# A change to a kernel

A Trainium2 kernel in Tile. Each change is traced through the code before it is run; then its result is given, and at the end why.

## The inputs

From the reference program:

~~~python
D_MODEL = 1024
BATCH = 1
SEQ = 256
DEPTH = 2
HEAD_DIM = 64
CONV_CH = 512
CONV_K = 3
FOX_HEADS = 8
FOX_WIDTH = FOX_HEADS * HEAD_DIM
EVEN_IN = 3 * CONV_CH + 3 * FOX_WIDTH + FOX_HEADS
Q_BLOCK = 128
NSA_GROUPS = 4
NSA_HPG = 4
NSA_HEADS = NSA_GROUPS * NSA_HPG
NSA_WIDTH = NSA_HEADS * HEAD_DIM
NSA_KV = NSA_GROUPS * HEAD_DIM
CMP_LEN = 32
CMP_STRIDE = 16
SLC_LEN = 64
SLC_TOPN = 16
WINDOW = 512
SLC_QCHUNK = 16
ODD_IN = NSA_WIDTH + 6 * NSA_KV + 3 * NSA_HEADS
REL_BUCKETS = 32
REL_MAX_DIST = 128
PEER_HEADS = 8
PEER_NKEYS = 128
PEER_EXPERTS = PEER_NKEYS * PEER_NKEYS
PEER_QDIM = 128
PEER_TOPK = 16
PEER_CHUNK = 128
N_EVEN = (DEPTH + 1) // 2
N_ODD = DEPTH // 2
EPS = 1e-6
NEG_INF = -1e30
FORCE_SCORE = 1e6
N_HEADS = D_MODEL // HEAD_DIM
SWA_Q_HEADS = N_HEADS // 2
SWA_KV_HEADS = max(1, SWA_Q_HEADS // 4)
MOBA_HEADS = N_HEADS - SWA_Q_HEADS
SWA_WIDTH = SWA_Q_HEADS * HEAD_DIM
SWA_KV_WIDTH = SWA_KV_HEADS * HEAD_DIM
MOBA_WIDTH = MOBA_HEADS * HEAD_DIM
def setup_inputs(seed=0):
    out = dict(first_inputs(seed))
    for name, value in second_inputs(seed + 1).items():
        if name != "x":
            out[name + "_2"] = value
    return out
def setup_inputs(seed=0):
    import zlib
    import numpy as np
    out = dict(_drawn_inputs(seed))
    spreads = {}
    factors = {'ada_b': 3.166,
     'even_q_g': 8.0,
     'even_k_g': 8.0,
     'odd_b_gate': 48.79,
     'odd_q_g': 8.0,
     'odd_k_g': 8.0,
     'odd_cmp_pos': 4.393,
     'ada_b_2': 2.764,
     'mix_b_in_2': 5.7,
     'attn_sinks_2': 4.736,
     'group_gain_2': 8.207,
     'rel_table': 4.234}
    for name, (base, spread) in spreads.items():
        noise = np.random.default_rng([zlib.crc32(name.encode()), seed]).standard_normal(out[name].shape)
        drawn = base * np.exp(spread * noise) if base else spread * noise
        out[name] = jnp.asarray(drawn.astype(out[name].dtype))
    for name, factor in factors.items():
        out[name] = (out[name] * factor).astype(out[name].dtype)
    return out
~~~

## The kernel

This version passes the check below. Parts that the changes do not touch are left out, as marked.

~~~python
import math
from contextlib import ExitStack
import numpy as np
import concourse.bass as bass
import concourse.tile as tile
from concourse import mybir
F32 = mybir.dt.float32
F32R = mybir.dt.float32r
U32 = mybir.dt.uint32
AF = mybir.ActivationFunctionType
ALU = mybir.AluOpType
AX = mybir.AxisListType
PSUM = bass.MemoryType.PSUM
DRAM = bass.MemoryType.DRAM
T = 256
D = 1024
KD = 8
NFF = 22
NCMP = 15
# ... lines 20 to 22 left out
def _nt(w):
    k, n = w.shape[0] // 128, w.shape[1] // 128
    return w.reshape(k, 128, n, 128).transpose(2, 1, 0, 3).reshape(n, 128, k * 128)
# ... lines 26 to 29 left out
def _rows2(w):
    return w.reshape(4, 2, 128, 512).transpose(0, 2, 1, 3).reshape(4, 128, 1024)
# ... lines 32 to 36 left out
    return np.concatenate([out, np.zeros((6, 128, 64), w.dtype)], axis=2)
# ... lines 38 to 40 left out
def _swa_perm():
    heads = [h for j in range(4) for h in (j, 4 + j)]
    return np.concatenate([np.arange(h * 64, h * 64 + 64) for h in heads])
def _nsa_perm():
    heads = [h for a in range(2) for j in range(4) for h in ((2 * a) * 4 + j, (2 * a + 1) * 4 + j)]
    return np.concatenate([np.arange(h * 64, h * 64 + 64) for h in heads])
def weight_tiles(i):
    out = []
    w = i["even_w_in"][0]
# ... lines 50 to 56 stand in the diff
    for layer in range(2):
        if layer == 1:
# ... lines 59 to 61 left out
            out += [_nt(np.concatenate([kc, vc, ks, kw], axis=1)),
                    _nt(_padcols(w[:, 2560:2608], 128)),
                    _rows2(np.concatenate([vs, vw], axis=1)),
                    _nt(w[:, :1024][:, pm]), _nt(i["odd_w_out"][0][pm])]
        out.append(_nt(i["peer_w_q"][layer]))
        out.append(i["peer_u"][layer].reshape(128, 128, 8, 128).transpose(0, 3, 2, 1).reshape(128, 128, 1024))
        out.append(i["peer_v"][layer].reshape(128, 128, 1024))
    sp = _swa_perm()
    for layer in range(2):
        for half in range(2):
            if half == 1:
# ... lines 73 to 79 stand in the diff
            u = _nt(i["ffn_w_up_2"][layer, half])
            out.append(np.stack([g, u], axis=1).reshape(2 * NFF, 128, 1024))
            out.append(_down(i["ffn_w_down_2"][layer, half]))
    return np.concatenate(out, axis=0)
def ada_tiles(i):
    a = [i["ada_w"][x].T.reshape(48, 128, 1024) for x in range(2)]
    a += [i["ada_w_2"][x].T.reshape(72, 128, 1024) for x in range(2)]
    return np.concatenate(a, axis=0)
def _cols(v):
    return np.ascontiguousarray(v.reshape(-1, 128).T)
class Cat:
    def __init__(self):
        self.parts, self.at, self.n = [], {}, 0
    def add(self, name, a):
        full = np.zeros((128, a.shape[1]), np.float32)
        full[:a.shape[0]] = a
        self.parts.append(full)
        self.at[name] = (self.n, self.n + a.shape[1])
        self.n += a.shape[1]
    def array(self):
        return np.concatenate(self.parts, axis=1)
def params(i):
# ... lines 102 to 108 left out
    c.add("even_qk", np.concatenate([dup(i["even_q_g"][0]), dup(i["even_k_g"][0])], axis=1))
    c.add("odd_qk", np.concatenate([dup(i["odd_q_g"][0])] + [dup(i["odd_k_g"][0, x]) for x in range(3)], axis=1))
# ... lines 111 to 113 left out
    c.add("b_f", bf)
    c.add("b_gate", i["odd_b_gate"][0][:, None])
# ... lines 116 to 122 stand in the diff
    return c
def key_rows(i):
    kb = np.zeros((2, 128, 256), np.float32)
    for x in range(2):
        kb[x, :64, :128] = i["peer_keys"][x, 0].T
        kb[x, 64:, 128:] = i["peer_keys"][x, 1].T
    return kb
# ... lines 130 to 163 left out
    id8 = np.zeros((128, 8), np.float32)
# ... lines 165 to 180 left out
class Prog:
    def __init__(self, tc, ctx, A, at, out, stop=None):
        self.tc, self.nc, self.ctx, self.A, self.at, self.out = tc, tc.nc, ctx, A, at, out
# ... lines 184 to 192 left out
        pt = lambda shape, name, dt=F32: self.pers.tile(shape, dt, name=name)
# ... lines 194 to 201 left out
        ada = list(range(8, 16)) + list(range(0, 8)) + list(range(16, 48))
        rest = list(range(48, 240))
        self.seq += [("a", x) for x in ada[:16]]
        ada = ada[16:]
        nw = at["nw"]
        every = {}
        for base in (33 + 8, 33 + 264 + 29 + 8):
            for n in range(256):
# ... lines 210 to 216 stand in the diff
                    if q:
                        self.seq.append(("a", q.pop(0)))
                        break
        assert not ada and not rest
        self.n_loaded = 0
        self.n_done = 0
        self.raws = {}
        self.w_ready = {}
# ... lines 225 to 230 stand in the diff
        return self.con[:rows, a:b]
    def p(self, name, rows=128):
        a, b = self.at["prm"].at[name]
        return self.prm[:rows, a:b]
    def _load(self):
        if self.n_loaded >= len(self.seq):
            return
        kind, x = self.seq[self.n_loaded]
        r = self.rawp.tile([128, 1024], F32, name="raw")
# ... lines 240 to 242 left out
    def _step(self):
# ... lines 244 to 246 left out
        kind, x = self.seq[self.n_done]
# ... lines 248 to 281 left out
    def pieces(self, width):
        n = 1024 // width
        while True:
            hi, lo = self.wtile()
            for j in range(n):
                s = slice(j * width, (j + 1) * width)
                yield hi[:, s], lo[:, s]
    def mm3(self, o, w, r, first, last, **k):
        nc = self.nc
# ... lines 291 to 296 stand in the diff
        blocks = blocks or self.pieces(128)
        n = n0
        if group == 2 and nk == 8:
            ps = [self.mmp.tile([128, 512], F32, name="mm") for _ in range(2)]
            w = [self.wtile(), self.wtile(look=1)]
            for k in range(nk):
# ... lines 303 to 308 stand in the diff
            yield
        while n < n1:
# ... lines 311 to 316 stand in the diff
    def rows_linear(self, width, nk, evac):
        blocks = self.pieces(width)
        ps = [self.mmp.tile([128, 512], F32, name="mm") for _ in range(2)]
        for k in range(nk):
            w = next(blocks)
            for t in range(2):
                s = slice(t * 128, t * 128 + 128)
                hh, hl = self.hhi[:, k, s], self.hlo[:, k, s]
                o = ps[t][:, :width]
                self.nc.tensor.matmul(o, hh, w[0], start=(k == 0), stop=False)
                self.nc.tensor.matmul(o, hh, w[1], start=False, stop=False)
                self.nc.tensor.matmul(o, hl, w[0], start=False, stop=(k == nk - 1))
            if k % 2 == 1 and k < nk - 1:
                yield
        for t in range(2):
            evac(t, ps[t][:, :width])
        yield
    def stat_add(self, st, sq, first, last):
        for t in range(2):
# ... lines 336 to 345 stand in the diff
        self.nc.vector.reciprocal(r2, r)
        return r2
    def spread(self, r):
        rb = self.mmp.tile([128, 512], F32, name="mm")
        for t in range(2):
            self.nc.tensor.matmul(rb[:, t * 128:(t + 1) * 128], r[:, t:t + 1].to_broadcast([128, 128]),
                                  self.c("ident"), start=True, stop=True)
        return rb[:, :T]
    def new_stat(self):
        st = self.stp.tile([128, 512], F32, name="st")
        return st
    def x_stats(self):
        self.st = self.new_stat()
# ... lines 359 to 363 left out
    def modulate(self, pool, a, b):
        nc = self.nc
        rb = self.spread(self.stat_rows(pool, self.st[:, :2], D))
# ... lines 367 to 381 left out
    def use_mod(self, block, layer, m):
        col, a = self.mod(block, layer, m)
# ... lines 384 to 391 left out
    def scale_col(self, block, layer, m, gain, out):
        s = self.use_mod(block, layer, m)
        self.nc.vector.scalar_tensor_tensor(out, s, 1.0, gain, op0=ALU.add, op1=ALU.mult)
        return out
    def split(self, hi, lo, full):
        self.nc.scalar.activation(hi, full, AF.Copy)
        self.nc.vector.tensor_tensor(lo, full, hi, ALU.subtract)
    def attn_pools(self, ctx):
# ... lines 400 to 408 stand in the diff
        for t in range(2):
            w = 128 * (t + 1)
            s = self.scp.tile([128, 2, 256], F32, name="sc")
            nc.tensor.matmul(s[:, :, :w], q[:, t * 128:(t + 1) * 128], kbd[:, :, :w], start=True, stop=more is None)
# ... lines 413 to 418 left out
        mn = ap.tile([128, 4], F32, name="mn")
        for t in range(2):
            for hd in range(2):
                a, b = (0, 128) if t == 0 else (128, 384)
                nc.vector.tensor_tensor_reduce(out=X[:, hd, a:b], in0=S[t][:, hd, :b - a],
                                               in1=bias[hd][:, 256 - (b - a):], op0=ALU.add, op1=ALU.min,
                                               scale=1.0, scalar=3.0e38, accum_out=mn[:, t * 2 + hd:t * 2 + hd + 1])
# ... lines 426 to 428 left out
        sm = ap.tile([128, 4], F32, name="sm")
# ... lines 430 to 454 left out
        t0 = self.ptp.tile([128, 512], F32, name="pt")
        for hd in range(2):
            nc.tensor.transpose(t0[:, hd * 128:(hd + 1) * 128], X[:, hd, 0:128], self.c("ident"))
        t1 = self.ptp.tile([128, 512], F32, name="pt")
# ... lines 459 to 466 left out
    def pv(self, o, parts):
        nc = self.nc
        for hd in range(2):
            for t in range(2):
                dst = o[hd * 64:(hd + 1) * 64, t * 128:(t + 1) * 128]
                mms = []
                for kind, a, b in parts:
                    if kind == "pt":
                        for k in range(t + 1):
                            j = 0 if t == 0 else 1 + k
                            mms.append((b(hd, k), a[:, hd, j * 128:(j + 1) * 128]))
                    else:
                        mms.append((a(hd), b(hd, t)))
                for n, (l, r) in enumerate(mms):
                    nc.tensor.matmul(dst, l, r, start=(n == 0), stop=(n == len(mms) - 1))
    @staticmethod
    def run(gen):
# ... lines 484 to 498 stand in the diff
                        next(side)
                    except StopIteration:
                        b = False
    @staticmethod
    def pipeline(gens, depth):
        live = []
        gens = list(gens)
        while gens or live:
            if gens and len(live) < depth:
                live.append(gens.pop(0))
            for g in list(live):
                try:
                    next(g)
                except StopIteration:
# ... lines 513 to 531 stand in the diff
        self.load_c("c")
# ... lines 533 to 539 stand in the diff
                self.check(f"mix{layer}")
                self.peer(layer)
# ... lines 542 to 555 left out
    def setup(self):
        nc, tc = self.nc, self.tc
        self.rvec = self.dram.tile([32, 128, 384], F32, name="rvec")
        self.biasC = self.dram.tile([128, 2, 16, NCMP], F32, name="biasC")
        with tc.tile_pool(name="su", bufs=1) as su, tc.tile_pool(name="sup", bufs=2, space=PSUM) as sup:
            cat, cap = self.at["scon"], self.at["sprm"]
            sc = su.tile([33, cat.n], F32, name="scon")
            nc.scalar.dma_start(sc, self.A["scon"][:33])
            tb = su.tile([33, 32], F32, name="tab")
# ... lines 565 to 577 stand in the diff
                pc = ps[:, :16 * NCMP].rearrange("p (n h) -> p n h", n=NCMP)
                for n in range(NCMP):
                    nc.tensor.matmul(pc[:, n], oc[:, t, n], tb[:, 0:16], start=True, stop=True)
                bc = su.tile([128, 16, NCMP], F32, name="bc", bufs=2)
                nc.scalar.activation(bc, pc.rearrange("p n h -> p h n"), AF.Copy, scale=-1.0)
                nc.scalar.dma_start(self.biasC[:, t], bc)
    def load_bias(self, pool, first, n, name):
# ... lines 585 to 589 left out
    def residual(self, pool, gate, stats=True):
        def evac(n, ps):
# ... lines 592 to 595 left out
        return evac
    def fox(self):
        nc, tc = self.nc, self.tc
        with ExitStack() as ctx:
            fp = ctx.enter_context(tc.tile_pool(name="fox", bufs=1, reuse_waits="tile"))
            self.attn_pools(ctx)
            ap = self.ap
# ... lines 603 to 608 stand in the diff
            qk = fp.tile([128, 4, T], F32, name="qT")
            kf = fp.tile([128, 4, T], F32, name="kT")
            kbd = [fp.tile([128, 2, T], F32, name=f"kbd{n}") for n in range(4)]
            for n in range(4):
                nc.gpsimd.memset(kbd[n], 0.0)
            st = self.new_stat()
            stv = st[:, :64].rearrange("p (t c) -> p t c", t=2)
# ... lines 616 to 672 stand in the diff
            cv = self.p("conv")
            hold = {}
            u = fp.tile([128, T + 2], F32, name="cu")
            nc.gpsimd.memset(u[:, 0:2], 0.0)
            def evac_conv(n, ps):
                c, w = divmod(n, 3)
# ... lines 679 to 681 left out
                elif w == 1:
                    nc.vector.tensor_tensor(u[:, 2:], ps, hold["cc"], ALU.mult)
                    y = fp.tile([128, T], F32, name="cy")
                    nc.vector.tensor_scalar(y, u[:, 2:], cv[:, 3 * c + 2:3 * c + 3], None, op0=ALU.mult)
                    for i in range(2):
                        nc.vector.scalar_tensor_tensor(y, u[:, i:i + T], cv[:, 3 * c + i:3 * c + i + 1], y,
                                                       op0=ALU.mult, op1=ALU.add)
                    hold["y"] = y
                else:
                    y = hold["y"]
# ... lines 692 to 698 stand in the diff
            self.next_mod = (self.scale_col(0, 0, 4, self.p("norm_g")[:, 8:16], self.dA[:, 8:16]),
                             self.use_mod(0, 0, 3))
            self.modulate(fp, *self.next_mod)
    def nsa(self):
        nc, tc = self.nc, self.tc
        with ExitStack() as ctx:
            fp = ctx.enter_context(tc.tile_pool(name="nsa", bufs=1, reuse_waits="tile"))
# ... lines 706 to 709 left out
            bias = self.load_bias(fp, 0, 16, "bias")
            biasC = fp.tile([128, 2, 16, NCMP], F32, name="biasCs")
# ... lines 712 to 715 left out
            g4 = self.p("odd_qk")
            nq = fp.tile([128, 1], F32, name="nq")
# ... lines 718 to 720 left out
            kf = fp.tile([128, 4, T], F32, name="kf")
# ... lines 722 to 724 left out
            st = self.new_stat()
            stv = st[:, :64].rearrange("p (t c) -> p t c", t=2)
# ... lines 727 to 737 left out
            rr = fp.tile([128, 2, 32], F32, name="rrs")
            rs = fp.tile([128, 2, 32], F32, name="rs")
            def rstd(a, b):
                nc.scalar.activation(rs[:, :, a:b], stv[:, :, a:b], AF.Sqrt, bias=self.c("eps"), scale=1.0 / 64)
                for t in range(2):
                    nc.vector.reciprocal(rr[:, t, a:b], rs[:, t, a:b])
            gT = fp.tile([128, T], F32, name="gT")
            nc.gpsimd.memset(gT, 0.0)
# ... lines 746 to 758 stand in the diff
                nc.tensor.transpose(pg[:, t * 128:(t + 1) * 128], gT[:, t * 128:(t + 1) * 128], self.c("ident"))
            for t in range(2):
                nc.vector.tensor_copy(gates[:, t].rearrange("p h b -> p (h b)"), pg[:, t * 128:t * 128 + 48])
            v = fp.tile([128, 2, 512], F32, name="v")
# ... lines 763 to 808 stand in the diff
                hb = [bias[:, (2 * a + s) * 4 + j] for s in range(2)]
# ... lines 810 to 823 stand in the diff
            self.next_mod = (self.scale_col(0, 1, 4, self.p("norm_g")[:, 24:32], self.dA[:, 24:32]),
                             self.use_mod(0, 1, 3))
            self.modulate(fp, *self.next_mod)
    def compress(self, fp, cpart, kvc, kvs, g4):
        nc = self.nc
        NB = 4 * NCMP
# ... lines 830 to 841 left out
        hp = self.ptp.tile([128, 512], F32, name="pt")
        for x in range(2):
            w1 = cpart(f"w1_{x}").rearrange("p (m c) -> p m c", m=16)
            rows = slice(64 * x, 64 * x + 64)
# ... lines 846 to 857 left out
        kp = self.ptp.tile([128, 512], F32, name="pt")
# ... lines 859 to 867 left out
        sp = self.ptp.tile([128, 512], F32, name="pt")
# ... lines 869 to 872 left out
        Kc = fp.tile([128, 2, 2, NCMP], F32, name="Kc")
# ... lines 874 to 886 left out
        vp = self.ptp.tile([128, 512], F32, name="pt")
# ... lines 888 to 894 left out
    def peer(self, layer):
        nc, tc = self.nc, self.tc
        outer = ExitStack()
        with ExitStack() as ctx:
            small = ctx.enter_context(tc.tile_pool(name="pe_s", bufs=1, reuse_waits="tile"))
            iT = small.tile([128, T], F32, name="iT")
            jT = small.tile([128, T], F32, name="jT")
            gT = small.tile([128, T], F32, name="gTp")
# ... lines 903 to 908 stand in the diff
                qT = rp.tile([128, 8, T], F32, name="qTp")
                def evac_q(n, ps):
                    nc.scalar.activation(qT[:, n], ps, AF.Copy)
                self.run(self.linear(0, 8, KD, self.h, evac_q, group=2))
# ... lines 913 to 918 left out
            gp3 = ctx.enter_context(tc.tile_pool(name="pe_g3", bufs=1, reuse_waits="tile"))
# ... lines 920 to 929 left out
            with tc.tile_pool(name="pe_w", bufs=3, space=PSUM, reuse_waits="tile") as wp:
# ... lines 931 to 956 left out
            acp = outer.enter_context(tc.tile_pool(name="pe_a", bufs=1, space=PSUM, reuse_waits="tile"))
# ... lines 958 to 967 left out
            for i in range(128):
# ... lines 969 to 972 left out
                for n in range(8):
                    s = slice(n * 128, n * 128 + 128)
                    self.mm3(acc[n // 2][:, (n % 2) * T:(n % 2 + 1) * T], (hi[:, s], lo[:, s]), r,
                             i == 0 and n % 2 == 0, i == 127, skip_group_check=True)
        with outer, tc.tile_pool(name="pe_e", bufs=1, reuse_waits="tile") as ep:
            gate = self.use_mod(0, layer, 5)
# ... lines 979 to 984 stand in the diff
        keys = rp.tile([128, 256], F32, name="keys")
        nc.scalar.dma_start(keys, self.A["keys"][layer])
        NEG = -3.0e38
        for t in range(2):
# ... lines 989 to 993 left out
                ps = rps.tile([128, 512], F32, name="rs")
# ... lines 995 to 1043 left out
            sm = rp.tile([128, 8], F32, name="esum")
# ... lines 1045 to 1048 left out
            ps = rps.tile([128, 512], F32, name="rs")
            for n, x in enumerate((sel[0], sel[1], e)):
                nc.tensor.transpose(ps[:, n * 128:(n + 1) * 128], x.rearrange("p h k -> p (h k)"), self.c("ident"))
            yield
            for n, x in enumerate((iT, jT, gT)):
                nc.scalar.activation(x[:, t * 128:(t + 1) * 128], ps[:, n * 128:(n + 1) * 128], AF.Copy)
            yield
    def post(self, pool, y, gain):
        nc = self.nc
        rb = self.spread(self.stat_rows(pool, self.sty[:, :2], D))
        self.x_stats()
        for k in range(KD):
# ... lines 1061 to 1066 stand in the diff
        s = self.scale_col(1, layer, 3 * j + 1, self.p("norm_pre")[:, (layer * 3 + j) * 8:(layer * 3 + j) * 8 + 8], d)
        return s, self.use_mod(1, layer, 3 * j)
# ... lines 1069 to 1075 left out
    def y_evac(self, pool, y):
        self.sty = self.new_stat()
        def evac(n, ps):
# ... lines 1079 to 1081 left out
    def ffn(self, layer, half):
        nc, tc = self.nc, self.tc
        j = 2 * half
        with tc.tile_pool(name="ffn", bufs=1, reuse_waits="tile") as fp:
# ... lines 1086 to 1102 left out
    def hybrid(self, layer):
        nc, tc = self.nc, self.tc
        with ExitStack() as ctx:
            fp = ctx.enter_context(tc.tile_pool(name="hyb", bufs=1, reuse_waits="tile"))
            self.attn_pools(ctx)
            bias = self.load_bias(fp, 16, 16, "bias2")
            self.modulate(fp, *self.pre_mod(layer, 1))
            mb = self.p(f"mix_b{layer}")
            nb = fp.tile([128, 13], F32, name="nb")
# ... lines 1112 to 1114 left out
            kb = [fp.tile([128, 2, T], F32, name=f"kbd{n}") for n in range(4)]
# ... lines 1116 to 1118 left out
            qb = fp.tile([128, 4, T], F32, name="qb")
            y = fp.tile([128, KD, T], F32, name="y")
            def put(dst, ps, b):
                for s in range(2):
                    e = slice(64 * s, 64 * s + 64)
                    nc.vector.tensor_scalar(dst[e, s], ps[e], b[e], None, op0=ALU.add)
            def evac(n, ps):
                if n == 0:
# ... lines 1127 to 1136 stand in the diff
            nc.scalar.dma_start(bv, self.A["bv"][layer])
            one = fp.tile([1, 128], F32, name="one1")
            nc.gpsimd.memset(one, 1.0)
            vb = fp.tile([128, 640], F32, name="vb")
            for half in range(2):
                ps = self.ptp.tile([128, 512], F32, name="pt")
                nc.tensor.matmul(ps[:, :320], one, bv[:, half * 320:(half + 1) * 320], start=True, stop=True)
                nc.scalar.activation(vb[:, half * 320:(half + 1) * 320], ps[:, :320], AF.Copy)
            blocks = self.pieces(320)
            def rows():
# ... lines 1147 to 1169 left out
            def pair(n):
                if n < 4:
                    hb = [bias[:, 4 * s + n] for s in range(2)]
                    PT = yield from self.softmax_pair(qa[:, n], ka, hb, sinks=(nskv[:, n],))
                    vv = lambda hd, k: v[:, k, hd * 64:hd * 64 + 64]
                else:
                    m = n - 4
# ... lines 1177 to 1198 stand in the diff
            gg = self.p(f"gain{layer}")
            for half in range(2):
                rb = self.spread(r4[:, 2 * half:2 * half + 2])
                for n in range(4 * half, 4 * half + 4):
                    t = fp.tile([128, T], F32, name="mt", bufs=3)
                    nc.vector.scalar_tensor_tensor(t, y[:, n], gg[:, n:n + 1], rb, op0=ALU.mult, op1=ALU.mult)
                    self.split(ohi[:, n], olo[:, n], t)
# ... lines 1206 to 1215 left out
    arrays["ada"] = ada_tiles(i)
# ... lines 1217 to 1240 left out
~~~

## The check

Each version is built for the chip and then run in the instruction-level simulator with its race detector on. The run must end, and the outputs must be finite and agree with the reference within bounds. A version can fail by a data race, a semaphore race, a deadlock, NaN or inf, wrong values, a read of memory that it has not written, or a refusal by the build. The simulator fills memory that was never written with NaN and refuses most reads of bytes that still belong to an earlier tile. Tile gives a tile its slot at its first write; tiles of one tag take their slots in the order in which the code first writes them, while other ready work may be reordered; a deadlock over slots is found when the kernel is built.

## Change 1, to the kernel above

~~~diff
--- before.py
+++ after.py
@@ -50,7 +50,7 @@
     f = np.zeros((D, 128), w.dtype)
     f[:, 0:8] = w[:, 3072:3080]
     f[:, 32:40] = w[:, 3072:3080]
-    out += [_nt(w[:, 1536:2560]), _rows2(w[:, 2560:3072]), _nt(f)]
+    out += [_nt(f), _nt(w[:, 1536:2560]), _rows2(w[:, 2560:3072])]
     cb, cc, ch = (_nt(w[:, a:a + 512]) for a in (0, 512, 1024))
     out.append(np.stack([cc, ch, cb], axis=1).reshape(12, 128, 1024))
     out.append(_nt(i["even_w_out"][0]))
@@ -73,7 +73,7 @@
                 w = i["mix_w_in_2"][layer]
                 out += [_nt(w[:, 512:640]), _nt(w[:, :512][:, sp]),
                         _halves(np.concatenate([w[:, 640:768], w[:, 1792:2304]], axis=1)),
-                        _nt(w[:, 768:1792])]
+                        np.stack([_nt(w[:, 768:1280]), _nt(w[:, 1280:1792])], axis=1).reshape(8, 128, 1024)]
                 wo = i["mix_w_out_2"][layer]
                 out.append(_nt(np.concatenate([wo[:512][sp], wo[512:]], axis=0)))
             g = _nt(i["ffn_w_gate_2"][layer, half])
@@ -116,7 +116,8 @@
     sp = _swa_perm()
     for x in range(2):
         b = i["mix_b_in_2"][x]
-        c.add(f"mix_b{x}", _cols(np.concatenate([b[512:640], b[:512][sp], b[768:1792]])))
+        qk = np.stack([b[768:1280].reshape(4, 128), b[1280:1792].reshape(4, 128)], axis=1).reshape(-1)
+        c.add(f"mix_b{x}", _cols(np.concatenate([b[512:640], b[:512][sp], qk])))
         gg = i["group_gain_2"][x]
         c.add(f"gain{x}", _cols(np.concatenate([gg[:512][sp], gg[512:]])))
         c.add(f"sinks{x}", np.broadcast_to(i["attn_sinks_2"][x][None, :], (128, 8)))
@@ -210,7 +211,7 @@
                 every[base + n] = 2 if n >= 128 else 3
         for s in range(nw):
             self.seq.append(("w", s))
-            if s >= 1 and len(ada) > 8:
+            if s >= 1 and len(ada) > 8 and s % 4 != 3:
                 self.seq.append(("a", ada.pop(0)))
             elif s in every and s % every[s] == 0:
                 for q in (ada, rest):
@@ -225,6 +226,7 @@
         self.ws = -1
         self.wslot = None
         self.split_to = -1
+        self.later = []
         self.pool_lo = 0
     def c(self, name, rows=128):
         a, b = self.at["con"].at[name]
@@ -291,6 +293,10 @@
         nc.tensor.matmul(o, w[0], r[0], start=first, stop=False, **k)
         nc.tensor.matmul(o, w[0], r[1], start=False, stop=False, **k)
         nc.tensor.matmul(o, w[1], r[0], start=False, stop=last, **k)
+    def flush(self):
+        todo, self.later = self.later, []
+        for f in todo:
+            f()
     def h(self, k):
         return self.hhi[:, k], self.hlo[:, k]
     def linear(self, n0, n1, nk, rhs, evac, blocks=None, group=1):
@@ -303,6 +309,7 @@
                 s = slice(k * 128, k * 128 + 128)
                 for q in range(2):
                     self.mm3(ps[q][:, :T], (w[q][0][:, s], w[q][1][:, s]), rhs(k), k == 0, k == nk - 1)
+            self.flush()
             for q in range(2):
                 evac(n + q, ps[q][:, :T])
             n += 2
@@ -311,6 +318,7 @@
             ps = self.mmp.tile([128, 512], F32, name="mm")
             for k in range(nk):
                 self.mm3(ps[:, :T], next(blocks), rhs(k), k == 0, k == nk - 1)
+            self.flush()
             evac(n, ps[:, :T])
             n += 1
             yield
@@ -336,10 +344,11 @@
             self.nc.tensor.matmul(st[:, t:t + 1], sq[:, t * 128:(t + 1) * 128], self.c("ones"),
                                   start=first and t == 0, stop=last, skip_group_check=True)
     def square_add(self, pool, st, chunk, first, last, on=None):
-        sq = pool.tile([128, T], F32, name="sq", bufs=2)
+        sq = pool.tile([128, T], F32, name="sq", bufs=3)
         self.nc.scalar.activation(sq, chunk, AF.Square)
-        self.stat_add(st, sq, first, last)
+        self.later.append(lambda: self.stat_add(st, sq, first, last))
     def stat_rows(self, pool, st, n, width=2):
+        self.flush()
         r = pool.tile([128, width], F32, name=f"rr{width}")
         self.nc.scalar.activation(r, st, AF.Sqrt, bias=self.c("eps"), scale=1.0 / n)
         r2 = pool.tile([128, width], F32, name=f"rq{width}")
@@ -400,9 +409,8 @@
         e = ctx.enter_context
         tc = self.tc
         self.scp = e(tc.tile_pool(name="sc", bufs=2, space=PSUM, reuse_waits="tile"))
-        self.ptp = e(tc.tile_pool(name="pt", bufs=2, space=PSUM, reuse_waits="tile"))
-        self.op = e(tc.tile_pool(name="op", bufs=1, space=PSUM, reuse_waits="tile"))
-        self.ap = e(tc.tile_pool(name="at", bufs=2, reuse_waits="tile"))
+        self.ptp = e(tc.tile_pool(name="pt", bufs=3, space=PSUM, reuse_waits="tile"))
+        self.ap = e(tc.tile_pool(name="at", bufs=3, reuse_waits="tile"))
     def softmax_pair(self, q, kbd, bias, more=None, sinks=None, gates=None):
         nc, ap = self.nc, self.ap
         S = []
@@ -484,15 +492,17 @@
         for _ in gen:
             pass
     @staticmethod
-    def together(main, side, per=1):
+    def together(main, side, per=1, lead=0):
         main, side = iter(main), iter(side)
         a = b = True
         while a or b:
             if a:
                 try:
-                    next(main)
+                    for _ in range(lead + 1):
+                        next(main)
                 except StopIteration:
                     a = False
+                lead = 0
             for _ in range(per):
                 if b:
                     try:
@@ -513,19 +523,23 @@
                     live.remove(g)
             yield
     def head_stat(self, pool, st, col, chunk, on_psum=True):
-        sq = pool.tile([128, T], F32, name="sq", bufs=2)
+        sq = pool.tile([128, T], F32, name="sq", bufs=3)
         self.nc.scalar.activation(sq, chunk, AF.Square)
-        for t in range(2):
-            self.nc.tensor.matmul(st[:, t, col:col + 2], sq[:, t * 128:(t + 1) * 128], self.c("blk2"),
-                                  start=True, stop=True)
-    def head_spread(self, r, col):
+        def add():
+            for t in range(2):
+                self.nc.tensor.matmul(st[:, t, col:col + 2], sq[:, t * 128:(t + 1) * 128], self.c("blk2"),
+                                      start=True, stop=True)
+        self.later.append(add)
+    def head_spread(self, r, cols):
         rb = self.ptp.tile([128, 512], F32, name="pt")
-        for t in range(2):
-            for s in range(2):
-                self.nc.tensor.matmul(rb[64 * s:64 * s + 64, t * 128:(t + 1) * 128],
-                                      r[:, t, col + s:col + s + 1].to_broadcast([128, 64]),
-                                      self.c("ident"), start=True, stop=True)
-        return rb[:, :T]
+        for n, col in enumerate(cols):
+            for t in range(2):
+                for s in range(2):
+                    c = n * T + t * 128
+                    self.nc.tensor.matmul(rb[64 * s:64 * s + 64, c:c + 128],
+                                          r[:, t, col + s:col + s + 1].to_broadcast([128, 64]),
+                                          self.c("ident"), start=True, stop=True)
+        return [rb[:, n * T:(n + 1) * T] for n in range(len(cols))]
     def build(self):
         nc, tc = self.nc, self.tc
         nc.sync.dma_start(self.con, self.A["con"])
@@ -533,7 +547,6 @@
         nc.scalar.dma_start(self.prm, self.A["prm"])
         nc.scalar.dma_start(self.xT, self.A["xT"])
         self._load(), self._load(), self._load(), self._load()
-        self.setup()
         try:
             for layer in range(2):
                 (self.fox if layer == 0 else self.nsa)()
@@ -565,13 +578,12 @@
             nc.scalar.dma_start(tb[:32], self.A["sprm"][:32])
             nc.vector.memset(tb[32:33], -BIG)
             part = lambda n: sc[:, cat.at[n][0]:cat.at[n][1]]
-            for h in range(32):
+            for a, b, kind in ((0, 16, "rel"), (16, 24, "swa"), (24, 32, "rel")):
                 ps = sup.tile([128, 512], F32, name="su1")
-                nc.tensor.matmul(ps[:, :384], tb[:, h:h + 1].to_broadcast([33, 128]),
-                                 part("swa" if 16 <= h < 24 else "rel"), start=True, stop=True)
-                rv = su.tile([128, 384], F32, name="rv", bufs=3)
-                nc.scalar.activation(rv, ps[:, :384], AF.Copy, scale=-1.0)
-                nc.scalar.dma_start(self.rvec[h], rv)
+                nc.tensor.matmul(ps[:b - a, :384], tb[:, a:b], part(kind), start=True, stop=True)
+                rv = su.tile([16, 384], F32, name="rv", bufs=3)
+                nc.scalar.activation(rv[:b - a], ps[:b - a, :384], AF.Copy, scale=-1.0)
+                nc.scalar.dma_start(self.rvec[a:b], rv[:b - a, None, :].to_broadcast([b - a, 128, 384]))
             oc = part("cmp").rearrange("p (t n q) -> p t n q", t=2, n=NCMP)
             for t in range(2):
                 ps = sup.tile([128, 512], F32, name="su1")
@@ -603,6 +615,7 @@
             self.x_stats()
             for k in range(KD):
                 self.x_chunk(fp, k)
+                self.flush()
             a = self.scale_col(0, 0, 1, self.p("norm_g")[:, 0:8], self.dA[:, 0:8])
             b = self.use_mod(0, 0, 0)
             self.modulate(fp, a, b)
@@ -616,57 +629,66 @@
             g2 = self.p("even_qk")
             nq = fp.tile([128, 1], F32, name="nq")
             nc.vector.tensor_scalar(nq, g2[:, 0:1], -0.125, None, op0=ALU.mult)
-            def evac_qk(n, ps):
-                dst = qk[:, n] if n < 4 else kf[:, n - 4]
-                self.head_stat(fp, stv, 2 * n, ps)
-                nc.vector.tensor_copy(dst, ps)
-            self.run(self.linear(0, 8, KD, self.h, evac_qk, group=2))
-            v = fp.tile([128, 2, 512], F32, name="v")
-            self.run(self.rows_linear(512, KD, lambda t, ps: nc.scalar.activation(v[:, t], ps, AF.Copy)))
-            rs = fp.tile([128, 2, 16], F32, name="rs")
-            nc.scalar.activation(rs, stv[:, :, :16], AF.Sqrt, bias=self.c("eps"), scale=1.0 / 64)
-            rr = fp.tile([128, 2, 16], F32, name="rrs")
-            nc.vector.reciprocal(rr, rs)
             lf = fp.tile([40, T], F32, name="lf")
             z = fp.tile([40, T], F32, name="z")
             z2 = fp.tile([40, T], F32, name="z2")
             ml = fp.tile([40, T], F32, name="ml")
             mr = fp.tile([40, 8, T], F32, name="mr")
+            one = fp.tile([40, T], F32, name="one")
+            id8 = self.c("id8")
+            nc.gpsimd.memset(one, 1.0)
+            nc.gpsimd.memset(ml, 0.0)
+            nc.gpsimd.memset(ml[32:40], 1.0)
+            nc.gpsimd.memset(mr, 0.0)
+            nc.gpsimd.tensor_copy(mr[0:8], id8[0:8, :, None].to_broadcast([8, 8, T]))
             def evac_f(n, ps):
                 nc.vector.tensor_scalar(z, ps[:40], self.p("b_f", 40), None, op0=ALU.add)
-            self.run(self.linear(0, 1, KD, self.h, evac_f))
-            nc.vector.tensor_scalar(z2, z, -1.0, None, op0=ALU.mult)
-            nc.vector.tensor_tensor(z2, z2, z, ALU.min)
-            nc.scalar.activation(z2, z2, AF.Exp)
-            nc.scalar.activation(z2, z2, AF.Ln, bias=1.0)
-            nc.vector.tensor_scalar(z, z, 0.0, None, op0=ALU.min)
-            nc.vector.tensor_tensor(z, z, z2, ALU.subtract)
-            one = fp.tile([40, T], F32, name="one")
-            nc.gpsimd.memset(one, 1.0)
-            nc.vector.tensor_tensor_scan(lf, one, z, 0.0, op0=ALU.mult, op1=ALU.add)
-            nc.gpsimd.memset(ml, 0.0)
-            nc.gpsimd.memset(mr, 0.0)
-            nc.vector.tensor_scalar(ml[0:8], lf[0:8], -1.0, None, op0=ALU.mult)
-            nc.gpsimd.memset(ml[32:40], 1.0)
-            id8 = self.c("id8")
-            nc.vector.tensor_copy(mr[0:8], id8[0:8, :, None].to_broadcast([8, 8, T]))
-            nc.vector.tensor_tensor(mr[32:40], lf[32:40, None, :].to_broadcast([8, 8, T]),
-                                    id8[32:40, :, None].to_broadcast([8, 8, T]), ALU.mult)
-            for n in range(8):
-                rb = self.head_spread(rr, 2 * n)
-                if n < 4:
-                    nc.vector.scalar_tensor_tensor(qk[:, n], qk[:, n], nq, rb, op0=ALU.mult, op1=ALU.mult)
-                else:
-                    for s in range(2):
-                        e = slice(64 * s, 64 * s + 64)
-                        nc.vector.scalar_tensor_tensor(kbd[n - 4][e, s], kf[e, n - 4], g2[e, 1:2], rb[e],
-                                                       op0=ALU.mult, op1=ALU.mult)
+                nc.vector.tensor_scalar(z2, z, -1.0, None, op0=ALU.mult)
+                nc.vector.tensor_tensor(z2, z2, z, ALU.min)
+                nc.scalar.activation(z2, z2, AF.Exp)
+                nc.scalar.activation(z2, z2, AF.Ln, bias=1.0)
+                nc.vector.tensor_scalar(z, z, 0.0, None, op0=ALU.min)
+            def finish_f():
+                nc.vector.tensor_tensor(z, z, z2, ALU.subtract)
+                nc.vector.tensor_tensor_scan(lf, one, z, 0.0, op0=ALU.mult, op1=ALU.add)
+                nc.gpsimd.tensor_tensor(mr[32:40], lf[32:40, None, :].to_broadcast([8, 8, T]),
+                                        id8[32:40, :, None].to_broadcast([8, 8, T]), ALU.mult)
+                nc.vector.tensor_scalar(ml[0:8], lf[0:8], -1.0, None, op0=ALU.mult)
+            def evac_qk(n, ps):
+                if n == 0:
+                    evac_f(n, ps)
+                    return
+                n -= 1
+                dst = qk[:, n] if n < 4 else kf[:, n - 4]
+                self.head_stat(fp, stv, 2 * n, ps)
+                nc.vector.tensor_copy(dst, ps)
+                if n == 1:
+                    finish_f()
+            self.run(self.linear(0, 9, KD, self.h, evac_qk, group=2))
+            v = fp.tile([128, 2, 512], F32, name="v")
+            rs = fp.tile([128, 2, 16], F32, name="rs")
+            rr = fp.tile([128, 2, 16], F32, name="rrs")
+            def rows_v():
+                yield from self.rows_linear(512, KD, lambda t, ps: nc.scalar.activation(v[:, t], ps, AF.Copy))
+            rows = rows_v()
+            next(rows)
+            self.flush()
+            nc.scalar.activation(rs, stv[:, :, :16], AF.Sqrt, bias=self.c("eps"), scale=1.0 / 64)
+            nc.vector.reciprocal(rr, rs)
+            self.run(rows)
             ohi = fp.tile([128, 8, T], F32R, name="ohi")
             olo = fp.tile([128, 8, T], F32R, name="olo")
             def pair(n):
+                rq, rk = self.head_spread(rr, (2 * n, 8 + 2 * n))
+                nc.vector.scalar_tensor_tensor(qk[:, n], qk[:, n], nq, rq, op0=ALU.mult, op1=ALU.mult)
+                for s in range(2):
+                    e = slice(64 * s, 64 * s + 64)
+                    nc.vector.scalar_tensor_tensor(kbd[n][e, s], kf[e, n], g2[e, 1:2], rk[e],
+                                                   op0=ALU.mult, op1=ALU.mult)
+                yield
                 PT = yield from self.softmax_pair(qk[:, n], kbd[n], [self.c("causal")] * 2,
                                                   more=(ml, mr[:, 2 * n:2 * n + 2]))
-                o = self.op.tile([128, 512], F32, name="o")
+                o = self.ptp.tile([128, 512], F32, name="pt")
                 self.pv(o, [("pt", PT, lambda hd, k: v[:, k, (2 * n + hd) * 64:(2 * n + hd + 1) * 64])])
                 self.split(ohi[:, 4 + n], olo[:, 4 + n], o[:, :T])
                 yield
@@ -692,7 +714,7 @@
                     nc.vector.tensor_tensor(y, ps, y, ALU.mult)
                     self.split(ohi[:, c], olo[:, c], y)
             self.together(self.linear(0, 12, KD, self.h, evac_conv),
-                          self.pipeline([pair(n) for n in range(4)], 2))
+                          self.pipeline([pair(n) for n in range(4)], 6))
             gate = self.use_mod(0, 0, 2)
             self.x_stats()
             self.run(self.linear(0, 8, KD, lambda k: (ohi[:, k], olo[:, k]), self.residual(fp, gate)))
@@ -746,13 +768,15 @@
             def evac_g(n, ps):
                 nc.scalar.activation(gT[:48], ps[:48], AF.Sigmoid, bias=self.p("b_gate", 48))
             self.run(self.linear(0, 1, KD, self.h, evac_g))
+            self.flush()
             rstd(0, 8)
             for n in range(4):
-                rb = self.head_spread(rr, 2 * n)
+                if n % 2 == 0:
+                    rbs = self.head_spread(rr, (2 * n, 2 * n + 2))
                 for s in range(2):
                     e = slice(64 * s, 64 * s + 64)
-                    nc.vector.scalar_tensor_tensor(kbd[n][e, s], kf[e, n], g4[e, 2 + n // 2:3 + n // 2], rb[e],
-                                                   op0=ALU.mult, op1=ALU.mult)
+                    nc.vector.scalar_tensor_tensor(kbd[n][e, s], kf[e, n], g4[e, 2 + n // 2:3 + n // 2],
+                                                   rbs[n % 2][e], op0=ALU.mult, op1=ALU.mult)
             gates = fp.tile([128, 2, 16, 3], F32, name="gates")
             pg = self.ptp.tile([128, 512], F32, name="pt")
             for t in range(2):
@@ -763,46 +787,59 @@
             Kc, Vc = self.compress(fp, cpart, kvc, kvs, g4)
             self.run(self.rows_linear(512, KD, lambda t, ps: nc.scalar.activation(v[:, t], ps, AF.Copy)))
             qT = fp.tile([128, 8, T], F32, name="qT")
-            sC = self.op.tile([128, 512], F32, name="o")
             def evac_q(n, ps):
-                self.head_stat(fp, stv, 16 + 2 * n if n < 8 else 0, ps) if False else self.head_stat(fp, stv, 8 + 2 * n, ps)
+                self.head_stat(fp, stv, 8 + 2 * n, ps)
                 nc.vector.tensor_copy(qT[:, n], ps)
-            self.run(self.linear(0, 8, KD, self.h, evac_q))
-            rstd(8, 24)
-            for n in range(8):
-                rb = self.head_spread(rr, 8 + 2 * n)
-                nc.vector.scalar_tensor_tensor(qT[:, n], qT[:, n], nq, rb, op0=ALU.mult, op1=ALU.mult)
+            def queries(a):
+                yield from self.linear(4 * a, 4 * a + 4, KD, self.h, evac_q)
+                self.flush()
+                rstd(8 + 8 * a, 16 + 8 * a)
             PcT = fp.tile([128, 4, T], F32, name="PcT")
-            for t in range(2):
+            ohi = fp.tile([128, 8, T], F32R, name="ohi")
+            olo = fp.tile([128, 8, T], F32R, name="olo")
+            def compressed(a):
+                for n in range(4 * a, 4 * a + 4):
+                    if n % 2 == 0:
+                        rbs = self.head_spread(rr, (8 + 2 * n, 10 + 2 * n))
+                    nc.vector.scalar_tensor_tensor(qT[:, n], qT[:, n], nq, rbs[n % 2], op0=ALU.mult, op1=ALU.mult)
+                yield
                 ps = self.scp.tile([128, 2, 256], F32, name="sc")
-                pc = ps.rearrange("p a b -> p (a b)")[:, :16 * NCMP].rearrange("p (h n) -> p h n", h=16)
-                for n in range(8):
-                    a, j = divmod(n, 4)
-                    dst = pc.rearrange("p (a s j) n -> p a s j n", a=2, s=2)[:, a, :, j]
-                    nc.tensor.matmul(dst, qT[:, n, t * 128:(t + 1) * 128], Kc[:, a], start=True, stop=True)
-                x = fp.tile([128, 16, NCMP], F32, name="xc", bufs=2)
-                nc.vector.tensor_tensor(x, pc, biasC[:, t], ALU.add)
-                mn = fp.tile([128, 16], F32, name="mnc", bufs=2)
+                for t in range(2):
+                    pc = ps[:, t, :8 * NCMP].rearrange("p (s j n) -> p s j n", s=2, j=4)
+                    for j in range(4):
+                        nc.tensor.matmul(pc[:, :, j], qT[:, 4 * a + j, t * 128:(t + 1) * 128], Kc[:, a],
+                                         start=True, stop=True)
+                yield
+                x = fp.tile([128, 2, 8, NCMP], F32, name="xc", bufs=2)
+                nc.vector.tensor_tensor(x, ps[:, :, :8 * NCMP].rearrange("p t (h n) -> p t h n", h=8),
+                                        biasC[:, :, 8 * a:8 * a + 8], ALU.add)
+                mn = fp.tile([128, 2, 8], F32, name="mnc", bufs=2)
                 nc.vector.tensor_reduce(mn, x, axis=AX.X, op=ALU.min)
-                nc.vector.tensor_tensor(x, x, mn[:, :, None].to_broadcast([128, 16, NCMP]), ALU.subtract)
+                xf = x.rearrange("p t h n -> p (t h) n")
+                nc.vector.tensor_tensor(xf, xf, mn.rearrange("p t h -> p (t h)")[:, :, None].to_broadcast([128, 16, NCMP]),
+                                        ALU.subtract)
                 nc.scalar.activation(x, x, AF.Exp, scale=-1.0)
-                sm = fp.tile([128, 16], F32, name="smc", bufs=2)
+                yield
+                sm = fp.tile([128, 2, 8], F32, name="smc", bufs=2)
                 nc.vector.tensor_reduce(sm, x, axis=AX.X, op=ALU.add)
-                r = fp.tile([128, 16], F32, name="rc", bufs=2)
+                r = fp.tile([128, 2, 8], F32, name="rc", bufs=2)
                 nc.vector.reciprocal(r, sm)
-                nc.vector.tensor_tensor(r, r, gates[:, t, :, 0], ALU.mult)
-                if t == 0:
-                    nc.vector.tensor_scalar(r, r, self.c("row31"), None, op0=ALU.mult)
+                nc.vector.tensor_tensor(r, r, gates[:, :, 8 * a:8 * a + 8, 0], ALU.mult)
+                nc.vector.tensor_scalar(r[:, 0], r[:, 0], self.c("row31"), None, op0=ALU.mult)
                 pc2 = fp.tile([128, 16, 32], F32, name="pc2", bufs=2)
                 nc.gpsimd.memset(pc2, 0.0)
-                nc.vector.tensor_tensor(pc2[:, :, :NCMP], x, r[:, :, None].to_broadcast([128, 16, NCMP]), ALU.mult)
+                nc.vector.tensor_tensor(pc2[:, :, :NCMP], xf,
+                                        r.rearrange("p t h -> p (t h)")[:, :, None].to_broadcast([128, 16, NCMP]),
+                                        ALU.mult)
+                yield
                 pp = self.ptp.tile([128, 512], F32, name="pt")
-                for g in range(4):
-                    nc.tensor.transpose(pp[:, g * 128:(g + 1) * 128],
-                                        pc2[:, 4 * g:4 * g + 4].rearrange("p j n -> p (j n)"), self.c("ident"))
-                nc.scalar.activation(PcT[:, :, t * 128:(t + 1) * 128], pp.rearrange("p (g q) -> p g q", g=4), AF.Copy)
-            ohi = fp.tile([128, 8, T], F32R, name="ohi")
-            olo = fp.tile([128, 8, T], F32R, name="olo")
+                for t in range(2):
+                    for g in range(2):
+                        nc.tensor.transpose(pp[:, (g * 2 + t) * 128:(g * 2 + t + 1) * 128],
+                                            pc2[:, 8 * t + 4 * g:8 * t + 4 * g + 4].rearrange("p j n -> p (j n)"),
+                                            self.c("ident"))
+                nc.scalar.activation(PcT[:, 2 * a:2 * a + 2], pp.rearrange("p (g q) -> p g q", g=2), AF.Copy)
+                yield
             def branch(n, br, res):
                 a, j = divmod(n, 4)
                 gv = gates.rearrange("p t (a s j) b -> p t a s j b", a=2, s=2)[:, :, a, :, j, br]
@@ -810,14 +847,19 @@
                 PT = yield from self.softmax_pair(qT[:, n], kbd[(br - 1) * 2 + a], hb, gates=gv)
                 res[n, br] = PT
                 if br == 2:
-                    o = self.op.tile([128, 512], F32, name="o")
+                    o = self.ptp.tile([128, 512], F32, name="pt")
                     vv = lambda base: (lambda hd, k: v[:, k, base + (2 * a + hd) * 64:base + (2 * a + hd) * 64 + 64])
                     self.pv(o, [("pt", res.pop((n, 1)), vv(0)), ("pt", res.pop((n, 2)), vv(256)),
                                 ("c", lambda hd: Vc[:, 2 * a + hd, j], lambda hd, t: PcT[:, 2 * a + hd, t * 128:(t + 1) * 128])])
                     self.split(ohi[:, n], olo[:, n], o[:, :T])
                     yield
             res = {}
-            self.run(self.pipeline([branch(n, br, res) for n in range(8) for br in (1, 2)], 2))
+            self.run(queries(0))
+            steps = []
+            for a in range(2):
+                steps.append(compressed(a))
+                steps += [branch(n, br, res) for n in range(4 * a, 4 * a + 4) for br in (1, 2)]
+            self.together(queries(1), self.pipeline(steps, 6))
             gate = self.use_mod(0, 1, 2)
             self.x_stats()
             self.run(self.linear(0, 8, KD, lambda k: (ohi[:, k], olo[:, k]), self.residual(fp, gate)))
@@ -903,6 +945,8 @@
             niT = small.tile([128, T], F32, name="niT")
             gp = ctx.enter_context(tc.tile_pool(name="pe_g", bufs=1, reuse_waits="tile"))
             G0 = gp.tile([128, 96, T], F32, name="G0")
+            if layer == 0:
+                self.setup()
             with ExitStack() as rc:
                 rp = rc.enter_context(tc.tile_pool(name="pe_r", bufs=1, reuse_waits="tile"))
                 rps = rc.enter_context(tc.tile_pool(name="pe_rp", bufs=2, space=PSUM, reuse_waits="tile"))
@@ -979,6 +1023,7 @@
             self.x_stats()
             ev = self.residual(ep, gate)
             for n in range(8):
+                self.flush()
                 ev(n, acc[n // 2][:, (n % 2) * T:(n % 2 + 1) * T])
     def router(self, layer, rp, rps, qT, iT, jT, gT):
         nc = self.nc
@@ -1061,6 +1106,7 @@
             t = pool.tile([128, T], F32, name="mt", bufs=3)
             nc.vector.scalar_tensor_tensor(t, y[:, k], gain[:, k:k + 1], rb, op0=ALU.mult, op1=ALU.mult)
             nc.vector.tensor_tensor(self.xT[:, k], self.xT[:, k], t, ALU.add)
+            self.flush()
             self.x_chunk(pool, k)
     def pre_mod(self, layer, j):
         d = self.dA[:, 32:40]
@@ -1127,10 +1173,10 @@
                     put(ka, ps, mb[:, 0:1])
                 elif n < 5:
                     nc.scalar.activation(qa[:, n - 1], ps, AF.Identity, bias=nb[:, n:n + 1], scale=-0.125)
-                elif n < 9:
-                    nc.scalar.activation(qb[:, n - 5], ps, AF.Identity, bias=nb[:, n:n + 1], scale=-0.125)
+                elif n % 2 == 1:
+                    nc.scalar.activation(qb[:, (n - 5) // 2], ps, AF.Identity, bias=nb[:, n:n + 1], scale=-0.125)
                 else:
-                    put(kb[n - 9], ps, mb[:, n:n + 1])
+                    put(kb[(n - 5) // 2], ps, mb[:, n:n + 1])
             self.run(self.linear(0, 5, KD, self.h, evac, group=2))
             v = fp.tile([128, 2, 640], F32, name="v")
             bv = fp.tile([1, 640], F32, name="bv")
@@ -1177,22 +1223,19 @@
                     hb = [bias[:, 8 + 2 * m + s] for s in range(2)]
                     PT = yield from self.softmax_pair(qb[:, m], kb[m], hb)
                     vv = lambda hd, k: v[:, k, 128 + (2 * m + hd) * 64:128 + (2 * m + hd) * 64 + 64]
-                o = self.op.tile([128, 512], F32, name="o")
+                o = self.ptp.tile([128, 512], F32, name="pt")
                 self.pv(o, [("pt", PT, vv)])
-                nc.scalar.activation(y[:, n], o[:, :T], AF.Copy)
-                sq = fp.tile([128, T], F32, name="sq", bufs=2)
+                nc.vector.tensor_copy(y[:, n], o[:, :T])
+                sq = fp.tile([128, T], F32, name="sq", bufs=3)
                 nc.scalar.activation(sq, o[:, :T], AF.Square)
+                yield
                 c = 2 * (n // 4)
                 for t in range(2):
                     nc.tensor.matmul(self.stg[:, c + t:c + t + 1], sq[:, t * 128:(t + 1) * 128], self.c("ones"),
                                      start=(n % 4 == 0 and t == 0), stop=(n % 4 == 3), skip_group_check=True)
                 yield
             self.stg = self.new_stat()
-            def mains():
-                g = self.linear(5, 13, KD, self.h, evac)
-                yield from g
-            self.run(mains())
-            self.run(self.pipeline([pair(n) for n in range(8)], 2))
+            self.together(self.linear(5, 13, KD, self.h, evac), self.pipeline([pair(n) for n in range(8)], 6))
             ohi = fp.tile([128, 8, T], F32R, name="ohi")
             olo = fp.tile([128, 8, T], F32R, name="olo")
             r4 = self.stat_rows(fp, self.stg[:, :4], 512, width=4)
~~~

### Trace

1. Hunks in order.
   - `weight_tiles`: gate tile `_nt(f)` moves first; hybrid q/k tiles are interleaved; `mix_b` columns likewise.
   - Load order: `s % 4 != 3` thins the ada loads.
   - `self.later`/`flush`: the statistic matmuls are deferred; `linear` and `stat_rows` flush; tag `sq` goes to 3 slots.
   - Pools: `op` removed, `pt` 2 to 3, `at` 2 to 3.
   - `together` gets `lead`; `head_spread` serves two columns per bank.
   - `setup` moves into `peer`, and its 32 matmuls become 3.
   - Fox: the forget gate joins the q/k linear; spreading moves into `pair`; pipeline depth 6.
   - NSA: `queries` and `compressed` split by a; depth 6.
   - `peer` and `post` get `flush` calls; hybrid overlaps linear with pairs.

2. Fox weight order. `_nt(f)` has n = 1, so one tile, then 8 q/k tiles, then 4 of `_rows2`. `linear(0, 9, ..., group=2)` does two outputs in the grouped `if` (tiles 0 and 1), then `while n < n1` takes n = 2..8 with 8 blocks each. That consumes 9 tiles, and `rows_linear` takes 4. In `evac_qk`, n = 0 goes to `evac_f`, and n = 1..8 become 0..7 after `n -= 1`. The last `dst` is `kf[:, 3]`. Counts agree.

3. Is the ada load ready at the end of fox? After 16 of the 48, tiles 16..47 remain; `len(ada) > 8` pops 24 of them, 16..39. Pops at s = 1, 2, 4, 5, 6, ..., 28, 29, 30 number 23, and the 24th is at s = 32. Fox uses 1+8+4+12+8 = 33 tiles, s = 0..32. Block 2 (16..23) is queued by s = 10, ahead of the output projection at s = 25. Block 4 (32..39) ends just after the last fox weight, before `scale_col(0, 0, 4, ...)` needs it. Whether `use_mod` steps the queue forward lies in the left-out lines 384 to 391. The queue order itself is still ahead of s = 33.

4. Gate mathematics. `mr[0:8]` and `ml` are initialised by gpsimd before use; `ml[32:40]` is overwritten by 1.0 after the zeroing on the same tile, and Tile orders those writes. `z` gets min(z,0) in `evac_f`, then `finish_f` subtracts `z2`, scans to `lf`, and fills `mr[32:40]` and `ml[0:8]`. The new gpsimd operands `lf`, `id8`, `mr` are all SBUF; PSUM, which GpSimd cannot touch according to the Trainium skill, is read only by `nc.vector.tensor_scalar(z, ps[:40]...`. `finish_f` runs at the third output, before any pair. Same values as before.

5. Deferral: can a pending `sq` be overwritten? The first fox group leaves one entry (head 0). Each later `linear` output flushes before its evac, so one is pending; the NSA k evacs, printed or not, pass through the same flush, with at most two from a grouped step. Three slots hold that. The last q/k head is flushed by `next(rows); self.flush()` before `AF.Sqrt` reads `stv`, and the writes precede that read in the trace. Flushing in the middle of the v group adds matmuls into the `st` bank, not the two `mm` banks, so the open accumulation keeps its written-bits. `first`/`last` were captured at append time and FIFO order is kept, so `start=first and t == 0` still comes first.

6. Is a statistic ever read before its flush? `stat_rows` begins with `self.flush()`. `rstd(0, 8)` and the one in `queries` follow explicit flushes. `sty` is read in `post` through `stat_rows`. Closed.

7. Does a deferred matmul outlive its pool? In `peer` the loop is `self.flush()` then `ev(n, ...)`, so the eighth residual's entry, with `sq` presumably from `ep`, is still pending when `ep` closes. `post` likewise flushes before `x_chunk(pool, k)`, leaving k = 7. In hybrid, `load_bias` is traced before `modulate`, so a bias tile in the new pool can be written in trace order before the late matmul reads the old `sq`. Releases depend on all accessors of a tile and are generated after tracing. If the late matmul counts as an accessor, the new tile waits for it, and that matmul needs only `sq` and `st`, so no cycle arises. If the pool exit freezes the accessors, the read would meet another tile's bytes. The printed lines do not decide it; this is the chief risk. The entry left after the last `post` is never issued and nothing printed reads its sum.

8. PSUM space: `sc` 2 + `pt` 3 = 5 banks, against 2 + 2 + 1 = 5 before. `setup` in `peer` uses 2 `sup` banks, opened after the fox pools close and closed before `rps` opens. Its SBUF (scon 4608 floats, if parts are 384+384+3840, about 18 KiB) sits beside `G0` of 96 KiB and is freed before `pe_r`; the total cannot be formed.

9. `setup` values: lhsT `tb[:, a:b]` is at most [33, 16], rhs [33, 384], output at most `ps[:16, :384]`, one bank. Row h equals the former broadcast row. The DMA source `rv[:b - a, None, :]` broadcasts with step 0 in a middle dim; a repeated source is allowed by the Trainium skill's DMA rules, and dim 0 remains the partition. Fox uses `causal` only; the rvec readers come later, in NSA and hybrid.

10. `head_spread`: columns n*256 + t*128 end at 512, one bank. Every matmul has start and stop, so clearing bits hurts no finished data. Fox columns 2n and 8+2n match `head_stat(..., 2 * n)` for q and k.

11. NSA schedule. Round 0: `compressed(0)` scales qT 0..3 after `queries(0)` has run. `queries(1)` reaches `rstd(16, 24)` at its fifth step, round 4; `compressed(1)` is tenth in `steps`, round 9 at the earliest. `PcT` for a = 0 is written in round 4. Branch (0, 2) enters in round 2, so its `pv` needs at least two yields in `softmax_pair`; equality still closes because older generators run first. The yields lie in left-out lines.

12. Compressed layout: `ps[:, t, :120]` gives (s, j, n), 8 heads by 15; `biasC[:, :, 8a:8a+8]` matches order (s, j). `pc2` index 8t + 4g + j; the transposed block goes to column (g*2+t)*128, so `pp` viewed as g by 256 is `PcT[:, 2a+g]`. Correct. `row31` applies to `r[:, 0]`, which is t = 0.

13. Slot deadlock with depth 6? In round 1 `compressed` holds one `sc` and the first branch wants two of 2. The third write waits for the vector add on `ps`, which needs only the earlier matmul and `biasC`, so it can be scheduled first. A `PT` of branch (n, 1) lives about two rounds, under three slots, if its tag uses the pool default. No cycle appears.

14. Hybrid: n = 5, 7, 9, 11 are q and 6, 8, 10, 12 are k; biases are stacked identically. Pair 7 enters at round 8 and needs n = 12, evacuated in round 7 by `main`, which runs before `side`. `stg`: n = 4 starts only after n = 3 has finished its column, since older generators go first.

15. Weighing: no certain fault is found. The riskiest access is the late read of `sq` past its pool; the line that calls it is `self.flush()` in `stat_rows`, and release-on-all-accessors closes it if late accessors count. The forecast is a pass, with that read as the likeliest failure.

Verdict before the run: it passes the check (chance of passing: 66 in 100).

### Result

The version deadlocked.

~~~text
DeadlockException: Deadlock detected!
Tile sc_12906 (needed by I-12907, InstMatmult from kernel.py::420) is waiting for a slot of tag 'sc' (without tag= or offset=, a tile's tag is its name) of pool 'sc' (bufs=2); all of that tag's slots are held by sc_12895, sc_12904.
Tile raw_12970 (needed by I-12971, InstDMACopy from kernel.py::242) is waiting for a slot of tag 'raw' (without tag= or offset=, a tile's tag is its name) of pool 'raw' (bufs=4); all of that tag's slots are held by raw_12767, raw_12808, raw_12864, raw_12913.
If the tiles on a line above must be live at the same time, raise bufs= for their tag or give some of them another tag.
  line 1279, in kernel: with tile.TileContext(nc) as tc:
~~~

## Trying a fix

The matmul at 420, I-12907, comes from the first matmul statement of `softmax_pair`, at t = 1. It wants sc_12906, with both of 2 slots held. Between sc_12895 and sc_12904 lie eight numbers, the eight matmuls of `compressed(0)`; so sc_12895 is its `ps`, and sc_12904 and sc_12906 are the t = 0 and t = 1 scores of branch (0, 1). The new `yield` before `x` puts the add that reads `ps` a round later, behind the next `queries(1)` output and its `tensor_copy(qT[:, n], ps)`. That copy likely waits for matmuls queued behind I-12907, and the add likely stays behind the copy; raw_12970 is a follow-on. A repair can trace the read of `ps` before the branch asks for slots. Removing that `yield` does so without a sixth bank; the other score writers already alternate safely.

~~~diff
--- before.py
+++ after.py
@@ -810,5 +810,4 @@
                         nc.tensor.matmul(pc[:, :, j], qT[:, 4 * a + j, t * 128:(t + 1) * 128], Kc[:, a],
                                          start=True, stop=True)
-                yield
                 x = fp.tile([128, 2, 8, NCMP], F32, name="xc", bufs=2)
                 nc.vector.tensor_tensor(x, ps[:, :, :8 * NCMP].rearrange("p t (h n) -> p t h n", h=8),
~~~

The add now follows its eight matmuls directly and needs only `ps` and `biasC`, so the branch's second score tile can take the freed slot. `PcT` is written one round earlier and `compressed(1)` still starts long after `queries(1)` ends. No space is added. The remaining risks are hidden ones: the late `sq` reads after a pool closes, `pt` or `at` slots across left-out yields, and the SBUF total. Passing is somewhat likelier than not. Chance of passing: 69 in 100.

The patched version passed the check.

The run confirms that tracing the add in the step of its score matmuls removes the deadlock; the patched version was not run on a chip. That the add stood behind `tensor_copy` on its engine stays likely, not shown. "the other score writers already alternate safely" guesses at left-out lines of `softmax_pair`; the run shows only that the patched schedule builds. The patch cures the fault for the check and gives up one step in which a `queries(1)` output lay between scores and add.

## Why change 1 failed

The deciding rule, from the message, is that a first write waits until one of its tag's slots is free; a release traced later cannot come if it depends on, or its engine's order holds it behind, work that waits for that write.

Before the change the compressed scores ran outside `pipeline`, in a plain loop over t, and `tensor_tensor(x, pc, ...)` followed its matmuls with no generator between them. No branch had started, so only the loop's own score tiles, one for each t, used the two slots.

On a chip. The build stops while the instructions are being ordered, so no program exists and nothing reaches a chip.

The trace in hindsight. Step 13 went wrong. It named the exact place, "the first branch wants two of 2", and dismissed it with "so it can be scheduled first". That the add needs only the earlier matmuls and `biasC` was taken as proof that it would be issued. Permission to reorder ready work does not help a release whose engine's order holds it behind work that waits for the stalled write.

Listing rounds 1 and 2 in code order would have shown the danger. Step 11 had already laid out rounds without counting `sc` slots.

Step 7 then ranked the late read of `sq` as the chief risk. The message does not concern it, and the patched version leaves that order as it was and passes the check. The weighing in step 15, "no certain fault is found", rested on step 13.

To carry over. When interleaved generators share a PSUM tag, count the tag's live tiles round by round in code order. If a release is traced after the write that needs its slot, do not count on reordering to save it when its engine's order is fixed, as by `manual_schedule`, or when it depends on work that waits for that write.
